# A change to a kernel

A Trainium2 kernel in raw Bass. Each change is traced through the code before it is run; then its result is given, and at the end why.

## The inputs

From the reference program:

~~~python
D_MODEL = 1024
BATCH = 1
SEQ = 512
DEPTH = 1
HEAD_DIM = 64
A_Q_HEADS = 8
A_KV_HEADS = 2
A_GROUP = A_Q_HEADS // A_KV_HEADS
B_GROUPS = ((128, 1), (512, 4), (2048, 16))
B_HEADS_PER_GROUP = 4
B_HEADS = B_HEADS_PER_GROUP * len(B_GROUPS)
GRID_W = 64
ROPE_THETA = 10000.0
Q_BLOCK = 128
N_EXPERTS = 16
EXPERT_FF = 1024
EC_CAPACITY_FACTOR = 2
NORM_EPS = 1e-6
NEG_INF = -1e30
A_Q_W = A_Q_HEADS * HEAD_DIM
A_KV_W = A_KV_HEADS * HEAD_DIM
B_W = B_HEADS * HEAD_DIM
B_OUT_W = B_HEADS_PER_GROUP * HEAD_DIM
N_IN = A_Q_W + 2 * A_KV_W + 3 * B_W + 2 * D_MODEL
kernel_name = "hybrid_gqa2drope_dilated_alibi_ecmoe"
_drawn_inputs = setup_inputs
def setup_inputs(seed: int = 0) -> dict:
    key = jax.random.key(seed)
    ks = jax.random.split(key, 16)
    f32 = jnp.float32
    nrm = lambda k, shape, fan_in: jax.random.normal(k, shape, f32) * (fan_in ** -0.5)
    gain = lambda k, shape: 1.0 + 0.02 * jax.random.normal(k, shape, f32)
    return {
        "x": jax.random.normal(ks[0], (BATCH, SEQ, D_MODEL), f32),
        "norm1_g": gain(ks[1], (DEPTH, D_MODEL)),
        "w_in": nrm(ks[2], (DEPTH, D_MODEL, N_IN), D_MODEL),
        "b_gates": 0.1 * jax.random.normal(ks[3], (DEPTH, 2 * D_MODEL), f32),
        "q_norm_g": gain(ks[4], (DEPTH, HEAD_DIM)),
        "k_norm_g": gain(ks[5], (DEPTH, HEAD_DIM)),
        "w_o_a": nrm(ks[6], (DEPTH, A_Q_W, D_MODEL), A_Q_W),
        "w_o_b": nrm(ks[7], (DEPTH, B_OUT_W, D_MODEL), B_OUT_W),
        "w_out": nrm(ks[8], (DEPTH, D_MODEL, D_MODEL), D_MODEL),
        "norm2_g": gain(ks[9], (DEPTH, D_MODEL)),
        "w_router": nrm(ks[10], (DEPTH, D_MODEL, N_EXPERTS), D_MODEL),
        "w_gate": nrm(ks[11], (DEPTH, N_EXPERTS, D_MODEL, EXPERT_FF), D_MODEL),
        "w_up": nrm(ks[12], (DEPTH, N_EXPERTS, D_MODEL, EXPERT_FF), D_MODEL),
        "w_down": nrm(ks[13], (DEPTH, N_EXPERTS, EXPERT_FF, D_MODEL), EXPERT_FF),
        "normf_g": gain(ks[14], (D_MODEL,)),
    }
def setup_inputs(seed=0):
    import zlib
    import numpy as np
    out = dict(_drawn_inputs(seed))
    spreads = {}
    factors = {'norm1_g': 7.175,
     'b_gates': 7.675,
     'q_norm_g': 8.0,
     'k_norm_g': 8.0,
     'norm2_g': 3.278,
     'normf_g': 2.876}
    for name, (base, spread) in spreads.items():
        noise = np.random.default_rng([zlib.crc32(name.encode()), seed]).standard_normal(out[name].shape)
        drawn = base * np.exp(spread * noise) if base else spread * noise
        out[name] = __import__('jax').numpy.asarray(drawn.astype(out[name].dtype))
    for name, factor in factors.items():
        out[name] = (out[name] * factor).astype(out[name].dtype)
    return out
~~~

## The kernel

This version passes the check below. Parts that the changes do not touch are left out, as marked.

~~~python
import math
from contextlib import ExitStack
import numpy as np
import concourse.bass as bass
from concourse import mybir
ALU = mybir.AluOpType
ACT = mybir.ActivationFunctionType
F32 = mybir.dt.float32
F32R = mybir.dt.float32r
AX = mybir.AxisListType.X
P = 128
SEQ = 512
D = 1024
NT = SEQ // P
KC = D // P
HD = 64
# ... lines 17 to 22 left out
NE = 16
FF = 1024
CAP = 2 * SEQ // NE
# ... lines 26 to 37 left out
RING = 4
SLOTS = 16
FIRST_PARTED, LAST_PARTED = range(8, 14), range(92, 96)
ONCE = (16, 7)
# ... lines 42 to 52 left out
def encoder_block(nc, x, norm1_g, w_in, b_gates, q_norm_g, k_norm_g, w_o_a, w_o_b, w_out, norm2_g,
# ... lines 54 to 64 left out
    def sb(name, shape, kib, dt=F32):
        return nc.alloc_sbuf_tensor_at(name, [P] + shape, dt, offset=base + int(kib * KIB))
# ... lines 67 to 76 left out
    W0 = 111.5
    x_in = sb("x_in", [NT, D], W0)
    g1_row = sb("g1_row", [D], W0 + 24)
    ones = sb("ones", [P], 76)
    rope_in = sb("rope_in", [2, NT, HD], W0 + 16)
    t1 = sb("t1", [A_HEADS + A_KV, HD], W0 + 16)
    t2 = sb("t2", [A_HEADS + A_KV, HD], W0 + 18.5)
    pT = sb("pT", [2, NT, SEQ], W0)
    probs_a = [sb(f"probs_a{i}", [SEQ], W0 + 16 + 2 * i) for i in range(3)]
    probs_b = [sb(f"probs_b{i}", [SEQ + 2 * P], W0 + at_) for i, at_ in enumerate((16, 19, 56))]
    vB = sb("vB", [NT, B_W], W0 + 22)
    vA = sb("vA", [NT, A_KV_W], W0 + 34)
    qA = sb("qA", [A_HEADS, SEQ], W0 + 36, F32R)
    kA = sb("kA", [A_KV, 2, SEQ], W0 + 52, F32R)
    dist = sb("dist", [NT, SEQ + 2 * P], W0 + 36)
    pT_dil = sb("pT_dil", [2, 2, SEQ], W0 + 48)
    q_parts = sb("q_parts", [2, A_HEADS, 2, HD], W0, F32R)
    k_parts = sb("k_parts", [2, A_KV, 3, HD], W0 + 8, F32R)
    squares = sb("squares", [D], W0 + 60)
    zA = sb("zA", [NT, A_HEADS + A_KV, HD], W0 + 60)
    qB = sb("qB", [NG, 2, SEQ], W0 + 60, F32R)
    kB = sb("kB", [2, NG, 2, SEQ], W0 + 72, F32R)
    qB_next = sb("qB_next", [2, SEQ], 105.5, F32R)
    stage_e = sb("stage_e", [2, SEQ], W0 + 60)
    m_a = sb("m_a", [SEQ], W0 + 48)
    m_b = sb("m_b", [SEQ], W0 + 50)
    mT_hi = sb("mT_hi", [KC, SEQ], W0 + 64, F32R)
    mT_lo = sb("mT_lo", [KC, SEQ], W0 + 80, F32R)
    x2 = sb("x2", [NT, D], 80)
    out_hi = sb("out_hi", [HALF_OUT, KC, P], W0, F32R)
    out_lo = sb("out_lo", [HALF_OUT, KC, P], W0 + 16, F32R)
    squares2 = sb("squares2", [D], 105.5)
# ... lines 109 to 114 left out
    slot_id = sb("slot_id", [CAP], 110)
    logit = sb("logit", [NT, NE], 110.25)
    w_rt = sb("w_rt", [KC, NE], 110.5)
    w_rt_wide = sb("w_rt_wide", [KC, 32], W0 + 28)
    four_parts = sb("four_parts", [2, P], W0 + 29)
    four_sum = sb("four_sum", [NE], W0 + 30)
    best = sb("best", [CAP], 101)
    left = sb("left", [2, SEQ // 2], 98)
    other = sb("other", [CAP], 100)
# ... lines 124 to 126 left out
    all_rows = sb("all_rows", [P], 102.5, F32R)
    same_row = sb("same_row", [2, NE, NT], 103)
    above = sb("above", [2, NE, NT], 105.5)
    within = sb("within", [2, NE, NT], 106, F32R)
# ... lines 131 to 148 stand in the diff
    xin_next = sb("xin_next", [SEQ], 102)
    xin_of = (xin_next, act[:, 0, :])
    slot_aff = sb("slot_aff", [2, 2], 109.5)
    sum_hi = sb("sum_hi", [3, D], W0, F32R)
    sum_lo = sb("sum_lo", [3, D], W0 + 16, F32R)
    ident_r = sb("ident_r", [P], W0 + 12, F32R)
# ... lines 155 to 161 stand in the diff
    ssq, rstd = small[:, 32:36], small[:, 36:40]
    neg_half = small[:, 40:80]
    ssqA, rstdA = small[:, 80:120], small[:, 120:160]
    nmax, rsum, rinv = small[:, 160:164], small[:, 164:168], small[:, 168:172]
    smax, ssum, sinv = small[:, 172:176], small[:, 176:180], small[:, 180:184]
    ssq_half = small[:, 184:192]
    gq, gk = sb("gq", [HD], W0 + 70), sb("gk", [HD], W0 + 70.25)
    with ExitStack() as ctx:
# ... lines 170 to 172 left out
        bank = [psum[:, i, :] for i in range(8)]
# ... lines 174 to 227 left out
        w_slot_in = [sem(f"w_slot_in{i}") for i in range(SLOTS + len(ONCE))]
        w_slot_used = [sem(f"w_slot_used{i}") for i in range(SLOTS + len(ONCE))]
# ... lines 230 to 266 left out
        xin_done = sem("xin_done")
# ... lines 268 to 293 left out
        g_at = {g: n for n, g in enumerate(groups)}
        bank_of = [n % 4 for n, g in enumerate(groups) if g[0] == "tok"]
# ... lines 296 to 315 left out
        def tile_summed(eng, c, p=None):
            if p is None:
                p = 2 if c == NT - 1 else 1
# ... lines 319 to 327 stand in the diff
            if m in ONCE:
                return SLOTS + ONCE.index(m)
            return (m - sum(n < m for n in ONCE)) % SLOTS
        N_PARTS = 2 * len(HALVES) * PAIRS
        tenants = [[m for m in range(N_PARTS) if place_of(m) == i] for i in range(SLOTS + len(ONCE))]
        def turn_of(m):
            return tenants[place_of(m)].index(m)
        def wait_part_used(eng, m):
            eng.wait_ge(w_slot_used[place_of(m)], turn_of(m) + 1)
        def wait_place_free(eng, m):
# ... lines 338 to 346 stand in the diff
        A_LEAD = 3
        A_FILL = [min(N_COL_A * KC, A_LEAD + 2 + (i + 1) * (N_COL_A * KC - A_LEAD - 2) // (NA - 2)) for i in range(NA)]
        B_FILL = ([2, 3, 4, 5, 6, 8, 8, 8], [3, 6, 8, 8, 11, 14, 16, 16])
        def filled_at(plan, g):
            return next(i for i, steps in enumerate(plan) if steps >= KC * (g + 1))
# ... lines 352 to 362 left out
        def sum_of(c, f):
            return bank[SUM_BANKS[c] + f] if c in SUM_BANKS else x2[:, c, SEQ * f:SEQ * f + SEQ]
        def wait_sum(eng, c, f):
            if c in SUM_BANKS:
                eng.wait_ge(scattered, 8 * (PAIRS - 1) + LAST_PIECES.index((c, f)) + 1)
            else:
                eng.wait_ge(added, 8 * (PAIRS - 1) + f + 1)
# ... lines 370 to 393 left out
        def _(sp):
            def load_x(c):
                sp.dma_start(x_in[:, c, :], x_t[:, c, :]).then_inc(x_tile_in[c], 16)
            def load_strip(n):
                s = strips[n]
                if n >= RING:
                    wait_split(sp, n - RING)
                raw = w_raw[:, n % RING]
                done = w_raw_in[n % RING]
                if s[0] == "wo":
                    cols = slice(P * s[1], P * (s[1] + 1))
                    sp.dma_start(raw[:, 0:OA, :], w_oa_k[:, :, cols]).then_inc(done, 16)
                    sp.dma_start(raw[:, OA:OA + OB, :], w_ob_k[:, :, cols]).then_inc(done, 16)
                    return
                if s[0] == "out":
                    sp.dma_start(raw, w_out_k[:, :, P * s[1]:P * (s[1] + 1)]).then_inc(done, 16)
# ... lines 410 to 413 left out
                    col = COL_BK + (s[1] * B_HPG + 2 * s[2]) * HD
                else:
                    col = {"a": COL_A, "v": COL_BV, "ga": COL_GA, "gb": COL_GB}[s[0]] + P * s[1]
# ... lines 417 to 424 stand in the diff
                wait_place_free(sp, m)
                sp.dma_start(wslot[place][:, :, :].rearrange("p k n -> p (k n)"),
                             rows_of(m // 2)[:, n * (m % 2):n * (m % 2) + n]).then_inc(w_slot_in[place], 16)
            def load_half(half):
                if parted(half):
# ... lines 430 to 439 stand in the diff
                if n == 1:
                    for c in range(1, NT):
# ... lines 442 to 464 stand in the diff
                cols = slice(SEQ * f, SEQ * f + SEQ)
                if c == 0:
                    sp.wait_ge(fin_act_done, f + 1)
                else:
                    sp.wait_ge(fin_done, sum(t > 0 for t, _ in OUT_PIECES[:n + 1]))
                sp.dma_start(out_t[:, c, cols], fin[:, c, cols]).then_inc(out_written, 16)
            sp.wait_ge(out_written, 16 * 2 * NT)
        @block.gpsimd
        def _(pool):
# ... lines 474 to 480 left out
            def two_part_power(first_sum, second_sum, into, summed, n, begun, b, counted, done, first):
                pool.tensor_scalar(first_sum, first_sum, 1.0 / D, EPS, ALU.mult, ALU.add).then_inc(begun, 1)
                pool.wait_ge(begun, b)
                pool.wait_ge(summed, n)
                pool.tensor_scalar(into, second_sum, 1.0 / D, first_sum, ALU.mult, ALU.add).then_inc(counted, 1)
                pool.wait_ge(counted, first + 1)
                pool.tensor_tensor(into, into, neg_half[:, 0:1], ALU.pow).then_inc(done, 1)
            def rstd_of_x(c):
                pool.wait_ge(sumsq_done, c + 1)
                power(ssq[:, c:c + 1], rstd[:, c:c + 1], 1, D, ms_done, rstd_done, c)
# ... lines 491 to 496 left out
            for c in range(NT):
# ... lines 498 to 503 left out
                power(ssq[:, c:c + 1], rstd[:, c:c + 1], 1, D, ms_done, rstd2, NT + c)
# ... lines 505 to 509 left out
            for n, (c, h) in enumerate(LOW_BY_POOL):
# ... lines 511 to 516 left out
            for i, c in enumerate(LAST_TILES):
                pool.wait_ge(ssq3, 2 * i + 1)
                two_part_power(ssq_half[:, 2 * c:2 * c + 1], ssq_half[:, 2 * c + 1:2 * c + 2], rstd[:, c:c + 1],
                               ssq3, 2 * i + 2, ssq3_summed, i + 1, ms_done, rstd3, 2 * NT + i)
        @block.scalar
        def _(act_):
# ... lines 523 to 530 left out
            def high_hT(c):
                act_.wait_ge(x_turned, c + 1)
                act_.activation(hT_hi[:, :, P * c:P * c + P], turned_two[c % 2], ACT.Copy).then_inc(hT_hi_done, 1)
            def split_hi(n):
# ... lines 535 to 542 left out
                raw, hi, _ = parts_of(n)
                act_.activation(hi, raw, ACT.Copy).then_inc(w_hi_done, 1)
# ... lines 545 to 555 left out
            high_hT(2)
            split_hi(2)
            high_hT(3)
            split_hi(3)
# ... lines 560 to 566 stand in the diff
            def read_tok(kind, p, c):
                n = g_at[("tok", kind, p, c)]
                src = bank[bank_of[n]][:, 0:2 * P]
                act_.wait_ge(proj_done, n + 1)
                if kind == "v":
                    act_.activation(vB[:, c, 2 * P * p:2 * P * (p + 1)], src, ACT.Copy)\
                        .then_inc(proj_read_act, 1)
                elif p < 2:
                    act_.activation(zA[:, c, 4 * p:4 * p + 4, :], src.rearrange("p (h d) -> p h d", d=HD),
                                    ACT.Copy).then_inc(proj_read_act, 1)
                else:
                    act_.activation(zA[:, c, 8:10, :], src[:, 0:P].rearrange("p (h d) -> p h d", d=HD), ACT.Copy)
                    act_.activation(vA[:, c, :], src[:, P:2 * P], ACT.Copy).then_inc(proj_read_act, 1)
            def read_turned(c):
                for b in range(3):
# ... lines 582 to 585 left out
                    if b < 2:
                        act_.activation(qA[:, 4 * b:4 * b + 4, cols], src, ACT.Copy, scale=SCALE)\
                            .then_inc(a_turned_read, 1)
                    else:
                        dst = kA[:, :, :, cols].rearrange("p k v i -> p (k v) i")
                        act_.activation(dst, src, ACT.Copy).then_inc(a_turned_read, 1)
# ... lines 592 to 610 left out
            def read_probs(u):
                head, c = divmod(u, NT)
# ... lines 613 to 616 left out
                last = act_.activation(pT[:, head % 2, :, cols],
                                       tp[(0, 3)[u % 2]][:, :].rearrange("p (k i) -> p k i", i=P), ACT.Copy)
                if u >= NA:
                    last = act_.activation(pT_dil[:, head % 2, :, cols],
                                           tp[1][:, 0:2 * P].rearrange("p (g i) -> p g i", i=P), ACT.Copy)
                last.then_inc(pT_done, 1)
            def read_o(i):
                act_.wait_ge(pv_done, i + 1)
                act_.activation(oT_hi[:, i, :], tp[2][:, :], ACT.Copy).then_inc(o_hi_done, 1)
            def high_col(g, hh):
                _, kind, grp, hp = col_groups[g]
                act_.wait_ge(proj_done, N_TOK + g + 1)
                src = bank[bank_of[N_TOK + g]]
                half = slice(HD * hh, HD * hh + HD)
# ... lines 631 to 657 left out
            for hp in range(2):
# ... lines 659 to 665 left out
                for u in range(first, end + 2):
# ... lines 667 to 681 left out
                    for g in range(2) if hp else ():
                        if u == first + filled_at(B_FILL[1], g) + 2:
                            n = g_at[("gate", 0, g)]
                            act_.wait_ge(proj_done, n + 1)
                            act_.activation(stage_e[:, g, :], bank[bank_of[n]], ACT.Copy)\
# ... lines 687 to 694 left out
            for j in range(KC):
# ... lines 696 to 710 left out
                act_.activation(mT_hi[:, j, :], m_a[:, :], ACT.Copy).then_inc(m_hi_done, 1)
            for n in range(len(strips) - RING, len(strips)):
                split_hi(n)
            def square_x2(n, c, p, cols, into):
# ... lines 715 to 717 left out
                act_.activation(squares2[:, cols], x2[:, c, cols], ACT.Square, accum_out=into).then_inc(sumsq2, 1)
            def square_tile(c):
                square_x2(c, c, None, slice(0, D), ssq[:, c:c + 1])
            def square_most(c):
                square_x2(c, c, 1, slice(0, D - 2 * P), ssq[:, c:c + 1])
            def square_rest(c):
                square_x2(c + 1, c, None, slice(D - 2 * P, D), ssq_half[:, 0:1])
            def read_h2(c):
# ... lines 726 to 728 left out
                act_.activation(h2T[:, c % 2, 0:HALF, :],
                                tp[2 * (c % 2)][:, :].rearrange("p (k i) -> p k i", i=P), ACT.Copy)\
                    .then_inc(h2T_act_done, 1)
            def route_exp(c):
                act_.wait_ge(smax_done, c + 1)
                act_.activation(logit[:, c, :], logit[:, c, :], ACT.Exp,
                                accum_out=ssum[:, c:c + 1]).then_inc(sexp_done, 1)
# ... lines 736 to 742 stand in the diff
                act_.activation(four_parts[:, :, :].rearrange("p c i -> p (c i)"), bank[logit_bank[1]][:, P:3 * P],
                                ACT.Copy).then_inc(four_parts_read, 1)
            def read_two(c):
                read_four_parts()
            for step, c in ((square_tile, 0), (square_tile, 1), (read_h2, 0), (read_h2, 1), (high_xn, 0),
# ... lines 748 to 750 left out
                step(c)
            act_.wait_ge(proj_done, len(groups))
            for n, (c, h) in enumerate(LOW_BY_POOL):
                cols = slice(SEQ * h, SEQ * h + SEQ)
                if n == 0:
                    act_.wait_ge(sumsq2, NT + 1)
                    act_.wait_ge(logits_done, NT)
# ... lines 758 to 764 stand in the diff
            def high_sum(c):
                act_.wait_ge(added, 8 * (PAIRS - 2) + 2 * c + 2)
                act_.activation(sum_hi[:, SUM_TILES.index(c), :], x2[:, c, :], ACT.Copy).then_inc(sum_hi_done, 1)
            def read_first_xin(n):
                act_.wait_ge(gathered, n + 1)
                act_.activation(xin_next[:, 2 * P * n:2 * P * n + 2 * P], bank[6 + n][:, 0:2 * P], ACT.Copy)\
                    .then_inc(xin_read, 1)
            def read_xin(p, f):
                act_.wait_ge(gathered, xin_count(p, f))
                act_.wait_ge(xin_turned, xin_count(p, f) - 2)
                act_.activation(xin_of[f][:, :], bank[6 + f][:, :], ACT.Copy).then_inc(xin_read, 1)
            def sigmoid(i):
                wait_part_used(act_, part_at(i // 2, w_gate, 1, i % 2, HALF - 1))
# ... lines 778 to 780 left out
            def read_act(i):
                act_.wait_ge(act_turned, i + 1)
                act_.activation(actT[:, i % 2, :, :],
                                bank[2 * (i % 2)][:, :].rearrange("p (k i) -> p k i", i=P),
                                ACT.Copy).then_inc(actT_done, 1)
            def high_y(p, e):
                wait_part_used(act_, part_at(p, w_down, 1, e, HALF - 1))
                if p and e == 0:
                    act_.wait_ge(added, 8 * p)
                for f in range(2):
                    act_.activation(y_hi[CAP * e:CAP * e + CAP, SEQ * f:SEQ * f + SEQ],
                                    bank[4 + e][CAP * f:CAP * f + CAP, :], ACT.Copy).then_inc(y_hi_done, 1)
# ... lines 793 to 795 left out
            for p in range(PAIRS):
                if p == PAIRS - 1:
                    act_.wait_ge(give_turned, PAIRS)
                    act_.dma_start(gf[0:1, :], normf_g).then_inc(gf_in, 16)
                    act_.activation(ident_r[:, :], ident[:, :], ACT.Copy).then_inc(ident_r_done, 1)
# ... lines 801 to 803 left out
                    for f in range(2):
                        act_.activation(gf[:, SEQ * f:SEQ * f + SEQ], bank[2 + f][:, :], ACT.Copy).then_inc(gf_done, 1)
                sigmoid(2 * p)
                if p == PAIRS - 1:
# ... lines 808 to 812 left out
                if p + 1 < PAIRS:
# ... lines 814 to 827 left out
            for f in range(2):
                cols = slice(SEQ * f, SEQ * f + SEQ)
                act_.activation(fin[:, 0, cols], fin[:, 0, cols], ACT.Copy, scale=rstd[:, 0:1]).then_inc(fin_act_done, 1)
        @block.tensor
        def _(pe):
# ... lines 833 to 855 left out
            def res_steps(p, c, k0, k1, parts_done=None):
# ... lines 857 to 863 left out
                for k in range(k0, k1):
                    if parts_done is not None:
                        pe.wait_ge(parts_done, k + 1)
                    mm = split_product(bank[bank_of[n]][:, 0:width * P], k, KC, [t[:, k, cols] for t in (mT_hi, mT_lo)],
                                       [w[:, some, k, :] for w in parts])
                if k1 == KC:
                    mm.then_inc(proj_done, 1)
            def tok_steps(group, n0, act_parts, k0, k1):
# ... lines 872 to 878 left out
                for k in range(k0, k1):
                    mm = split_product(bank[bank_of[n]][:, 0:2 * P], k, KC, [t[:, k, cols] for t in act_parts],
                                       [w[:, s:s + 2, k, :] for w in (w_hi, w_lo)])
                if k1 == KC:
                    mm.then_inc(proj_done, 1)
            def tok_group(group, n0, act_parts):
                tok_steps(group, n0, act_parts, 0, KC)
            def col_steps(group, n0, k0, k1):
# ... lines 887 to 890 left out
                for k in range(k0, k1):
                    mm = split_product(bank[bank_of[n]], k, KC, [w[:, n0 % RING, k, :] for w in (w_hi, w_lo)],
                                       [t[:, k, :] for t in (hT_hi, hT_lo)])
                if k1 == KC:
                    mm.then_inc(proj_done, 1)
# ... lines 896 to 913 left out
            def first_group(c):
# ... lines 915 to 932 left out
                for k in range(KC):
                    mm = pe.matmul(into, hT_lo[:, k, cols], w_hi[:, s:s + 2, k, :], start=False, stop=(k == KC - 1))
                mm.then_inc(proj_done, 1)
# ... lines 936 to 939 left out
            for f in range(2):
                mm = pe.matmul(bank[2 + f][:, :], ones[0:1, :], g1_row[0:1, SEQ * f:SEQ * f + SEQ],
                               start=True, stop=True)
            mm.then_inc(g1_spread, 1)
# ... lines 944 to 962 left out
            def scores_a(u):
# ... lines 964 to 966 left out
                for v in range(2):
                    mm = pe.matmul(pp[u % 3][:, :], qA[:, h, P * c:P * c + P],
                                   kA[:, h // (A_HEADS // A_KV), v, :], start=(v == 0), stop=(v == 1))
                mm.then_inc(score_done, 1)
            def scores_b(u):
# ... lines 972 to 975 left out
                for g in range(NG):
                    dst = scores_two[u % 2][:, 0:SEQ] if g == 0 else \
                        scores_two[u % 2][:, SEQ + P * (g - 1):SEQ + P * g]
                    for v in range(2):
                        keys = kB[:, head % 2, g, v, :] if g == 0 else kB[:, head % 2, g, v, cols]
                        mm = pe.matmul(dst, q_of(head // 2, head % 2, g)[:, cols], keys, start=(v == 0), stop=(v == 1))
                mm.then_inc(score_done, 1)
# ... lines 983 to 995 left out
            def values_a(i):
# ... lines 997 to 1000 left out
                for k in range(NT):
                    for hh in range(2):
                        mm = pe.matmul(tp[2][HD * hh:HD * hh + HD, :], vA[:, k, HD * kv:HD * kv + HD],
                                       pT[:, hh, k, :], start=(k == 0), stop=(k == NT - 1))
                mm.then_inc(pv_done, 1)
            def values_b(hp):
# ... lines 1007 to 1013 left out
                for g in range(1, NG):
                    for c in range(NT):
                        for hh in range(2):
                            v0 = HD * (g * B_HPG + 2 * hp + hh)
                            cols = slice(P * c, P * c + P)
                            mm = pe.matmul(tp[2][HD * hh:HD * hh + HD, cols], vB[:, c, v0:v0 + HD],
                                           pT_dil[:, hh, g - 1, cols], start=False, stop=(g == NG - 1),
                                           skip_group_check=True)
                mm.then_inc(pv_done, 1)
# ... lines 1023 to 1074 left out
            for j in range(KC):
# ... lines 1076 to 1084 left out
                for b, (k0, k1) in enumerate(((0, OA), (OA, OA + OB))):
                    for k in range(k0, k1):
                        mm = split_product(tp[2 * (j % 2) + b][:, :], k - k0, k1 - k0,
                                           [w[:, n0 % RING, k, :] for w in (w_hi, w_lo)],
                                           [t[:, k, :] for t in (oT_hi, oT_lo)])
                    mm.then_inc(branch_done, 1)
# ... lines 1091 to 1099 left out
            def route(c, k0=0, k1=KC):
# ... lines 1101 to 1104 left out
                for k in range(k0, k1):
                    mm = pe.matmul(bank[logit_bank[c]][:, 0:NE], h2T[:, c % 2, k, :], w_rt[:, k, :],
                                   start=(k == 0), stop=(k == KC - 1))
                if k1 == KC:
                    mm.then_inc(logits_done, 1)
            def route_two():
# ... lines 1111 to 1113 left out
                for k in range(KC):
                    j = k % 4
                    mm = pe.matmul(bank[logit_bank[1]][32 * j:32 * j + 32, P:3 * P], w_rt_wide[:, k, :],
                                   h2T[:, 0:2, k, :], start=(k < 4), stop=(k >= 4))
                mm.then_inc(four_parts_done, 1)
# ... lines 1119 to 1171 left out
            def gather_slots(p, into):
# ... lines 1173 to 1177 left out
                for c in range(NT):
                    mm = pe.matmul(into[:, 0:4], pick[:, c, :, :], aff_parts[:, c, 2 * p:2 * p + 2, :],
                                   start=(c == 0), stop=(c == NT - 1))
                mm.then_inc(slots_gathered, 1)
            def gather_first(c, n):
                cols = slice(2 * P * n, 2 * P * n + 2 * P)
                for part in (xn_hi, xn_lo):
                    mm = pe.matmul(bank[6 + n][:, 0:2 * P], pick[:, c, :, :], part[:, c, cols],
                                   start=(c == 0 and part is xn_hi), stop=(c == NT - 1 and part is xn_lo))
                if c == NT - 1:
                    mm.then_inc(gathered, 1)
# ... lines 1189 to 1194 left out
            def gather(p, f):
# ... lines 1196 to 1201 left out
                for c in range(NT):
                    for part in (xn_hi, xn_lo):
                        mm = pe.matmul(bank[6 + f][:, :], pick[:, c, :, :], part[:, c, cols],
                                       start=(c == 0 and part is xn_hi), stop=(c == NT - 1 and part is xn_lo))
                mm.then_inc(gathered, 1)
            def turn_xin(p, f):
                pe.wait_ge(xin_read, xin_count(p, f))
                for k in range(HALF):
                    t = pe.transpose(bank[6 + f][:, P * k:P * k + P], xin_of[f][:, P * k:P * k + P], ident[:, :])
                t.then_inc(xin_turned, 1)
            def turn_pick(p, into):
                for c in range(NT):
                    t = pe.transpose(into[:, P * c:P * c + P],
                                     pick[:, c, :, :].rearrange("p a s -> p (a s)").bitcast(F32),
# ... lines 1216 to 1247 stand in the diff
                    part = act[:, i % 2, :].rearrange("p (i k) -> p k i", k=NT)[:, k, :]
                    t = pe.transpose(bank[2 * (i % 2)][:, P * k:P * k + P], part, ident[:, :])
                t.then_inc(act_turned, 1)
            def down(p, e, between):
                pe.wait_ge(actT_done, 2 * p + e + 1)
                if p:
                    pe.wait_ge(y_lo_done, 4 * (p - 1) + 2 * e + 2)
                    if p < PAIRS - 1 or e == 0:
# ... lines 1256 to 1260 left out
                for h in range(2):
                    for k in range(HALF):
                        m = part_at(p, w_down, h, e, k)
                        if k % PART == 0:
                            wait_part_in(pe, m)
                        for f in range(2):
                            mm = pe.matmul(bank[4 + e][CAP * f:CAP * f + CAP, :],
                                           actT[:, e, k, CAP * h:CAP * h + CAP],
                                           wslot[place_of(m)][:, k % PART, SEQ * f:SEQ * f + SEQ],
                                           start=(h == 0 and k == 0), stop=(h == 1 and k == HALF - 1))
                        if k % PART == PART - 1:
                            mm.then_inc(w_slot_used[place_of(m)], 1)
                        between(HALF * h + k)
            def scatter(p, tiles):
                pe.wait_ge(give_done, p + 1)
                pe.wait_ge(y_lo_done, 4 * p + 4)
                for c in tiles:
                    for f in range(2):
                        if c >= 2:
                            pe.wait_ge(added, 8 * p + 2 * (c - 2) + f + 1)
                        elif c and p + 1 < PAIRS:
                            pe.wait_ge(xin_done, xin_count(p + 1, f))
                        for part in (y_hi, y_lo):
                            mm = pe.matmul(bank[added_bank(c, f)][:, :], give[:, p % 2, P * c:P * c + P],
                                           part[:, SEQ * f:SEQ * f + SEQ], start=(part is y_hi), stop=(part is y_lo))
                        mm.then_inc(scattered, 1)
# ... lines 1287 to 1296 left out
            def between_gates(p):
                def first(step):
                    if step == 1:
                        turn_first_xin(1)
                    if step == 3:
# ... lines 1302 to 1313 left out
            def spread_gf():
                pe.wait_ge(gf_in, 16)
                pe.wait_ge(ones_row_set, 1)
                pe.wait_ge(give_done, PAIRS)
                for f in range(2):
                    mm = pe.matmul(bank[2 + f][:, :], ones_row[0:1, :], gf[0:1, SEQ * f:SEQ * f + SEQ],
                                   start=True, stop=True)
                mm.then_inc(gf_spread, 1)
# ... lines 1322 to 1379 left out
            for n, (c, f) in enumerate(LAST_PIECES):
                pe.wait_ge(y_lo_done, 4 * (PAIRS - 1) + 2 + f + 1)
                into = sum_of(c, f) if c in SUM_BANKS else bank[4 + f]
                for part in (y_hi, y_lo):
                    mm = pe.matmul(into[:, :], give[:, (PAIRS - 1) % 2, P * c:P * c + P],
                                   part[:, SEQ * f:SEQ * f + SEQ], start=(part is y_hi and c not in SUM_BANKS),
                                   stop=(part is y_lo), skip_group_check=True)
                mm.then_inc(scattered, 1)
        @block.vector
        def _(dve):
            steps = [0]
            def settle(ins):
                ins.then_inc(dve_step, 1)
                steps[0] += 1
                dve.wait_ge(dve_step, steps[0])
# ... lines 1395 to 1485 left out
            def low_col(g, hh):
                _, kind, grp, hp = col_groups[g]
                dve.wait_ge(col_hi_done, 2 * g + hh + 1)
                src = bank[bank_of[N_TOK + g]]
                half = slice(HD * hh, HD * hh + HD)
# ... lines 1491 to 1554 left out
            for j in range(KC):
# ... lines 1556 to 1569 left out
                for b, m in enumerate((m_a, m_b)):
# ... lines 1571 to 1581 left out
            def add_residual(p, c):
# ... lines 1583 to 1587 left out
                part = x2[:, c, P * first:P * (first + width)]
                dve.tensor_tensor(part, part, bank[bank_of[n]][:, 0:P * width], ALU.add).then_inc(proj_read_dve, 1)
            def read_h2(c, n=None, k0=HALF, k1=KC):
                dve.wait_ge(x2_turned, c + 1 if n is None else n)
                if c >= 2 and k0 == HALF:
                    dve.wait_ge(logits_done, c - 1)
                dve.tensor_copy(h2T[:, c % 2, k0:k1, :],
                                tp[2 * (c % 2) + 1][:, P * (k0 - HALF):P * (k1 - HALF)]
                                .rearrange("p (k i) -> p k i", i=P)).then_inc(h2T_dve_done, 1)
            def route_max(c):
# ... lines 1598 to 1600 left out
                dve.tensor_scalar(logit[:, c, :], bank[logit_bank[c]][:, 0:NE], smax[:, c:c + 1], rstd[:, c:c + 1],
# ... lines 1602 to 1604 left out
                settle(dve.reciprocal(sinv[:, c:c + 1], ssum[:, c:c + 1]))
                dve.tensor_scalar(aff[:, c, :], logit[:, c, :], sinv[:, c:c + 1], None, ALU.mult)\
                    .then_inc(aff_done, 1)
            def low_xn(c, h):
# ... lines 1609 to 1615 stand in the diff
            dve.wait_ge(gains_in, 16 * 3)
            settle(dve.tensor_tensor(w_rt[:, :, :], w_rt[:, :, :], g2.unsqueeze(2).to_broadcast([P, KC, NE]),
                                     ALU.mult))
            for c in range(NT):
# ... lines 1620 to 1638 left out
            read_h2(3, NT, HALF, KC - 2)
# ... lines 1640 to 1653 left out
            for r in range(CAP // 8):
                eight = best[lanes, 8 * r:8 * r + 8]
                settle(dve.max(eight, row))
                if r < CAP // 8 - 1:
# ... lines 1658 to 1682 left out
            def make_pick(p, tiles=range(NT)):
                part = slice(tiles[0], tiles[-1] + 1)
                wide = [P, len(tiles), 2, CAP]
                place = slot_id[:, :].unsqueeze(1).unsqueeze(1).to_broadcast(wide)
                own = pos[:, part, 2 * p:2 * p + 2].unsqueeze(3).to_broadcast(wide)
                if p:
                    dve.wait_ge(give_turned, p)
                dve.tensor_tensor(pick[:, part, :, :], place, own, ALU.is_equal).then_inc(pick_done, 1)
            def read_first_turned(n):
# ... lines 1692 to 1694 left out
                dve.tensor_tensor(xinT[:, 2 * n:2 * n + 2, :],
                                  bank[4 + n][:, 0:2 * P].rearrange("p (k i) -> p k i", i=P), gain, ALU.mult)\
                    .then_inc(xin_done, 1)
            def read_turned_xin(p, f):
                dve.wait_ge(xin_turned, xin_count(p, f))
                gain = g2_rows[:, HALF * f:HALF * f + HALF].unsqueeze(2).to_broadcast([P, HALF, P])
                dve.tensor_tensor(xinT[:, HALF * f:HALF * f + HALF, :],
                                  bank[6 + f][:, :].rearrange("p (k i) -> p k i", i=P), gain, ALU.mult)\
                    .then_inc(xin_done, 1)
# ... lines 1704 to 1710 left out
            def read_give(p, src):
                dve.wait_ge(give_turned, p + 1)
                dve.tensor_copy(give[:, p % 2, :], src[:, :]).then_inc(give_done, 1)
            def activate(i):
# ... lines 1715 to 1718 left out
                wait_part_used(dve, part_at(i // 2, w_up, 1, i % 2, HALF - 1))
# ... lines 1720 to 1723 left out
            def low_y(p, e):
                for f in range(2):
                    dve.wait_ge(y_hi_done, 4 * p + 2 * e + f + 1)
                    rows, cols = slice(CAP * e, CAP * e + CAP), slice(SEQ * f, SEQ * f + SEQ)
                    dve.tensor_tensor(y_lo[rows, cols], bank[4 + e][CAP * f:CAP * f + CAP, :],
                                      y_hi[rows, cols].bitcast(F32), ALU.subtract).then_inc(y_lo_done, 1)
# ... lines 1730 to 1776 left out
            for f in range(2):
                part = x2[:, 2, SEQ * f:SEQ * f + SEQ]
                dve.wait_ge(scattered, 8 * (PAIRS - 1) + LAST_PIECES.index((2, f)) + 1)
# ... lines 1780 to 1791 left out
def shape_constants():
    f = np.float32
    token = NT * np.arange(P)[:, None] + np.arange(NT)[None, :]
    half = HD // 2
# ... lines 1796 to 1830 left out
~~~

## The check

Each version is built for the chip and then run in the instruction-level simulator with its race detector on. The run must end, and the outputs must be finite and agree with the reference within bounds. A version can fail by a data race, a semaphore race, a deadlock, NaN or inf, wrong values, a read of memory that it has not written, or a refusal by the build. The simulator fills memory that was never written with NaN and refuses most reads of bytes that still belong to an earlier tile.

## Change 1, to the kernel above

~~~diff
--- before.py
+++ after.py
@@ -131,18 +131,18 @@
     rank = sb("rank", [2, NE, NT], 106.5)
     HALF = KC // 2
     PART = HALF // 2
-    wide_slot = [sb(f"wslot{i}", [HALF * D], kib) for i, kib in
-                 enumerate((W0 + 32, 0, 16, W0 + 48, 32, 64, W0 + 64, W0 + 80))]
+    double_slot = [sb(f"wslot{i}", [KC * D], kib) for i, kib in enumerate((0, W0 + 64, 32, W0 + 32))]
+    wide_slot = [double_slot[(i - 1) % 8 // 2][:, HALF * D * (i % 2 == 0):][:, 0:HALF * D] for i in range(8)]
     wslot = [wide[:, PART * D * i:PART * D * (i + 1)].rearrange("p (k n) -> p k n", n=D)
              for wide in wide_slot for i in range(2)]
-    wslot += [sb(f"wslot_once{i}", [PART, D], 48 + 8 * i) for i in range(2)]
+    wslot += [sb(f"wslot_once{i}", [PART, D], 64 + 8 * i) for i in range(2)]
     xn_hi = sb("xn_hi", [NT, D], W0, F32R)
     xn_lo = sb("xn_lo", [NT, D], W0 + 16, F32R)
     xn_raw = [sb(f"xn_raw{i}", [SEQ], kib) for i, kib in enumerate((107.5, 96))]
-    y_hi = sb("y_hi", [D], 48, F32R)
-    y_lo = sb("y_lo", [D], 52, F32R)
-    give = sb("give", [2, SEQ], 56, F32R)
-    actT = sb("actT", [2, NT, P], 60)
+    y_hi = sb("y_hi", [D], 64, F32R)
+    y_lo = sb("y_lo", [D], 68, F32R)
+    give = sb("give", [2, SEQ], 72, F32R)
+    actT = sb("actT", [2, NT, P], 76)
     xinT = sb("xinT", [KC, 2 * CAP], 96)
     pick = sb("pick", [NT, 2, CAP], 100, F32R)
     act = sb("act", [2, SEQ], 105.5)
@@ -155,7 +155,7 @@
     gf = sb("gf", [D], 100)
     ones_row = sb("ones_row", [P], 111)
     fin = sb("fin", [NT, D], W0)
-    junk = sb("junk", [2, SEQ], 60)
+    junk = sb("junk", [2, SEQ], 76)
     g2 = small[:, 8:16]
     g2_rows = small[:, 192:200]
     bg = small[:, 16:32]
@@ -319,9 +319,19 @@
             eng.wait_ge(proj_read_dve, N_COL + g_at[("res", p, c)] - RES0 + 1)
         HALVES = [(w, h, e) for e in range(2) for h in range(2) for w in (w_gate, w_up)]
         HALVES += [(w_down, h, e) for e in range(2) for h in range(2)]
+        BY_MATRIX = [(w, h, e) for e in range(2) for w in (w_gate, w_up) for h in range(2)] + HALVES[8:]
         PAIRS = NE // 2
         def part_at(p, matrix, h, e, k):
-            return 2 * (len(HALVES) * p + HALVES.index((matrix, h, e))) + k // PART
+            return 2 * (len(HALVES) * p + halves_of(p).index((matrix, h, e))) + k // PART
+        def halves_of(p):
+            return BY_MATRIX if p else HALVES
+        def first_of_transfer(m):
+            half = m // 2
+            if parted(half):
+                return m
+            return 4 * (half // 2) if doubled(half) else 2 * half
+        def doubled(half):
+            return half % len(HALVES) < 8 and FIRST_PARTED.stop <= half < (PAIRS - 1) * len(HALVES)
         def parted(half):
             return half < SLOTS // 2 or half in FIRST_PARTED or half in LAST_PARTED
         def place_of(m):
@@ -338,9 +348,9 @@
             if turn_of(m):
                 eng.wait_ge(w_slot_used[place_of(m)], turn_of(m))
         def wait_part_in(eng, m):
-            if m % 2 and not parted(m // 2):
+            if first_of_transfer(m) != m:
                 return
-            own = [n for n in tenants[place_of(m)] if n <= m and (n % 2 == 0 or parted(n // 2))]
+            own = [n for n in tenants[place_of(m)] if n <= m and first_of_transfer(n) == n]
             eng.wait_ge(w_slot_in[place_of(m)], 16 * len(own))
         col_groups = [g for g in groups if g[0] == "col"]
         N_COL_A = 2 * NG + 1
@@ -417,8 +427,9 @@
                 sp.dma_start(raw, w_in_k[:, :, col:col + P]).then_inc(done, 16)
             def rows_of(half):
                 p, entry = divmod(half, len(HALVES))
-                matrix, h, e = HALVES[entry]
-                return matrix[0, 2 * p + e].rearrange("(h p k) n -> h p (k n)", h=2, p=P)[h]
+                matrix, h, e = halves_of(p)[entry]
+                order = "(h p k) n -> h p (k n)" if matrix is w_down else "(p h k) n -> h p (k n)"
+                return matrix[0, 2 * p + e].rearrange(order, h=2, p=P)[h]
             def load_part(m):
                 n = PART * D
                 place = place_of(m)
@@ -430,10 +441,24 @@
                     load_part(2 * half)
                     load_part(2 * half + 1)
                     return
+                if doubled(half):
+                    if half % 2:
+                        return
+                    for m in range(2 * half, 2 * half + 4):
+                        wait_place_free(sp, m)
+                    p, entry = divmod(half, len(HALVES))
+                    matrix, _, e = halves_of(p)[entry]
+                    place = place_of(2 * half)
+                    sp.dma_start(double_slot[place // 4][:, :],
+                                 matrix[0, 2 * p + e].rearrange("(p k) n -> p (k n)", p=P)).then_inc(w_slot_in[place], 16)
+                    return
                 wait_place_free(sp, 2 * half)
                 wait_place_free(sp, 2 * half + 1)
                 place = place_of(2 * half)
                 sp.dma_start(wide_slot[place // 2][:, :], rows_of(half)).then_inc(w_slot_in[place], 16)
+            def load_first(*places):
+                for i in places:
+                    load_part(tenants[i][0])
             load_x(0)
             for n in range(len(strips)):
                 load_strip(n)
@@ -442,23 +467,20 @@
                         load_x(c)
                 if strips[n] == ("wo", 2):
                     sp.wait_ge(pv_done, OA + OB)
-                    load_half(0)
+                    load_first(14, 15)
                 if strips[n] == ("out", D // P - 1):
                     sp.wait_ge(branch_done, 2 * KC)
                     for c in range(NT):
                         sp.dma_start(x2[:, c, :], x_t[:, c, :]).then_inc(x_again_in[c], 16)
                     sp.wait_ge(proj_done, g_at[("gate", KC - 1, 1)] + 1)
-                    load_half(1)
-            load_half(2)
+                    load_first(2, 3)
+            load_first(4, 5)
             sp.wait_ge(m_lo_done, KC)
-            load_part(6)
-            load_part(8)
+            load_first(0, 1)
             wait_split(sp, len(strips) - 1)
-            load_part(9)
-            load_part(10)
+            load_first(10, 11)
             sp.wait_ge(proj_done, len(groups))
-            for m in (7, 11, 12, 13, 14, 15, 16, 17):
-                load_part(m)
+            load_first(6, SLOTS + 1, 7, 8, 9, 12, 13, SLOTS)
             for half in range(9, len(HALVES) * PAIRS):
                 load_half(half)
             for n, (c, f) in enumerate(OUT_PIECES):
@@ -560,7 +582,7 @@
             for dst, src in ((g2, norm2_g[0]), (bg, b_gates[0])):
                 act_.dma_start(dst, src.rearrange("(k p) -> p k", p=P),
                                allow_slow_non_contiguous=True).then_inc(gains_in, 16)
-            act_.dma_start(g2_rows, norm2_g[0].rearrange("(h p k) -> p h k", h=2, p=P),
+            act_.dma_start(g2_rows, norm2_g[0].rearrange("(p h k) -> p h k", h=2, p=P),
                            allow_slow_non_contiguous=True).then_inc(gains_in, 16)
             act_.dma_start(w_rt[:, :, :], w_router[0].rearrange("(k p) e -> p k e", p=P)).then_inc(router_in, 16)
             act_.dma_start(slot_id[:, :], slots).then_inc(router_in, 16)
@@ -736,7 +758,7 @@
             def high_xn(c):
                 act_.wait_ge(rstd2, c + 1)
                 act_.activation(xn_hi[:, c, :].rearrange("p (h k i) -> p h k i", h=2, k=HALF),
-                                x2[:, c, :].rearrange("p (h i k) -> p h k i", h=2, k=HALF), ACT.Copy,
+                                x2[:, c, :].rearrange("p (i h k) -> p h k i", h=2, k=HALF), ACT.Copy,
                                 scale=rstd[:, c:c + 1]).then_inc(xn_hi_done, 1)
             def read_four_parts():
                 act_.wait_ge(four_parts_done, 1)
@@ -758,7 +780,7 @@
                 if n >= 2:
                     act_.wait_ge(xn_lo_pool, n - 1)
                 act_.activation(xn_raw[n % 2][:, :].rearrange("p (k i) -> p k i", k=HALF),
-                                x2[:, c, cols].rearrange("p (i k) -> p k i", k=HALF), ACT.Copy,
+                                x2[:, c, :].rearrange("p (i h k) -> p h k i", h=2, k=HALF)[:, h], ACT.Copy,
                                 scale=rstd[:, c:c + 1]).then_inc(xn_copied, 1)
             act_.wait_ge(aff_done, NT)
             act_.activation(aff_parts[:, :, :, 0], aff[:, :, :], ACT.Copy).then_inc(aff_hi_done, 1)
@@ -1216,32 +1238,33 @@
                                      ident[:, :])
                 t.then_inc(give_turned, 1)
             def gate_up(p, e, between):
-                for h in range(2):
-                    if p or h:
+                steps = [(n, h, k) for n in range(2) for h in range(2) for k in range(HALF)]
+                if p == 0:
+                    steps.sort(key=lambda step: step[1])
+                for step, (n, h, k) in enumerate(steps):
+                    m = part_at(p, (w_gate, w_up)[n], h, e, k)
+                    if k == 0 and (p or h):
                         pe.wait_ge(xin_done, xin_count(p, h))
-                    if h == 0 and p == PAIRS - 1 and e:
+                    if step == 0 and p == PAIRS - 1 and e:
                         pe.wait_ge(gf_done, 2)
-                    if h == 0 and p:
+                    if step == 0 and p:
                         pe.wait_ge(actT_done, 2 * p - 1 + e)
                         if e == 0:
                             pe.wait_ge(slot_aff_done, 4 * (p + 1))
                         else:
                             pe.wait_ge(give_done, p + 1)
-                    for n, w in enumerate((w_gate, w_up)):
-                        for k in range(HALF):
-                            m = part_at(p, w, h, e, k)
-                            if k % PART == 0:
-                                wait_part_in(pe, m)
-                            if m < 2 and k % PART == 0:
-                                pe.wait_ge(xin_done, m + 1)
-                            for f in range(2):
-                                mm = pe.matmul(bank[2 * e + n][CAP * f:CAP * f + CAP, :],
-                                               xinT[:, HALF * h + k, CAP * e:CAP * e + CAP],
-                                               wslot[place_of(m)][:, k % PART, SEQ * f:SEQ * f + SEQ],
-                                               start=(h == 0 and k == 0), stop=(h == 1 and k == HALF - 1))
-                            if k % PART == PART - 1:
-                                mm.then_inc(w_slot_used[place_of(m)], 1)
-                            between(2 * HALF * h + HALF * n + k)
+                    if k % PART == 0:
+                        wait_part_in(pe, m)
+                    if m < 2 and k % PART == 0:
+                        pe.wait_ge(xin_done, m + 1)
+                    for f in range(2):
+                        mm = pe.matmul(bank[2 * e + n][CAP * f:CAP * f + CAP, :],
+                                       xinT[:, HALF * h + k, CAP * e:CAP * e + CAP],
+                                       wslot[place_of(m)][:, k % PART, SEQ * f:SEQ * f + SEQ],
+                                       start=(h == 0 and k == 0), stop=(h == 1 and k == HALF - 1))
+                    if k % PART == PART - 1:
+                        mm.then_inc(w_slot_used[place_of(m)], 1)
+                    between(step)
             def turn_act(i):
                 pe.wait_ge(act_done, i + 1)
                 for k in range(NT):
@@ -1609,7 +1632,8 @@
                 dve.wait_ge(xn_hi_done, c + 1)
                 cols = slice(SEQ * h, SEQ * h + SEQ)
                 dve.scalar_tensor_tensor(xn_lo[:, c, cols].rearrange("p (k i) -> p k i", k=HALF),
-                                         x2[:, c, cols].rearrange("p (i k) -> p k i", k=HALF), rstd[:, c:c + 1],
+                                         x2[:, c, :].rearrange("p (i h k) -> p h k i", h=2, k=HALF)[:, h],
+                                         rstd[:, c:c + 1],
                                          xn_hi[:, c, cols].rearrange("p (k i) -> p k i", k=HALF).bitcast(F32),
                                          ALU.mult, ALU.subtract).then_inc(xn_lo_done, 1)
             dve.wait_ge(router_in, 16 * 2)
~~~

### Trace

1. Hunks in order.
 - Slots: four 32 KiB `double_slot`, eight `wide_slot` views, once-slots moved to 64 and 72; `y_hi`, `y_lo`, `give`, `actT` and `junk` move up 16 KiB.
 - Helpers: `BY_MATRIX`, `halves_of`, `first_of_transfer`, `doubled`; `part_at` and `wait_part_in` use them.
 - sp: `rows_of` order for gate and up, the doubled DMA, `load_first`, new first-load order.
 - Scalar: the `g2_rows` source order, the `high_xn` and `xn_raw` reads.
 - Tensor: `gate_up` as one list of 16 steps, gate before up for p ≥ 1.
 - Vector: the `low_xn` read.

2. Slot addresses. `KC * D` fp32 is 32768 bytes; `HALF * D` is 16384. `double_slot[(i - 1) % 8 // 2]` gives: i=0 double 3, second half, W0+48; i=1 at 0; i=2 at 16; i=3 at W0+64; i=4 at W0+80; i=5 at 32; i=6 at 48; i=7 at W0+32. The highest end is W0+96 = 207.5 KiB, the same end as the old wide slot 7, so there is no growth. In places: 0,1 at W0+48; 2,3 at 0; 4,5 at 16; 6,7 at W0+64; 8,9 at W0+80; 10,11 at 32; 12,13 at 48; 14,15 at W0+32; 16 at 64; 17 at 72.

3. Do the moved small buffers collide? `y_hi` 64..68 and `y_lo` 68..72 lie in once-slot 16 (m=16); `give` 72..76 and `actT` 76..80 in once-slot 17 (m=7). `x2` starts at 80. Part 16 is `w_down`, h=0, e=0, read before `high_y(0,0)` passes `wait_part_used(act_, part_at(p, w_down, 1, e, HALF - 1))`. Part 7 is the second part of (w_up, 1, 0) in `HALVES`; `actT` is written after `activate(0)` has waited for that very part and `turn_act` has run. Old pairing: once-slots at 48 and 56 under the same buffers; all moved by 16 together, and no wide slot now covers 64..80. The turn of the first pick against part 7 is on left-out lines, but the tensor order of pair 0 is unchanged (step 8).

4. Is each region free at its first load? First tenants: places 0..6 hold m=0..6, place 7 m=8, 8 m=9, up to 14 m=15, place 15 m=17, 16 m=16, 17 m=7. By address, old against new:
 - `pv_done`: W0+32 then, places 14,15 now: W0+32.
 - last gate's `proj_done`: address 0 then, places 2,3 now: 0.
 - next: 16 then, places 4,5 now: 16.
 - `m_lo_done, KC`: W0+48 then (`m_a`, `m_b`), places 0,1 now: W0+48.
 - last split: 32..48 then, places 10,11 now: 32..48.
 - all `proj_done`: 48..80 and W0+64..96 then; 6,17,7,8,9,12,13,16 now cover exactly those.
 Every region keeps its gate. The calls name 18 places, each once, hence m=0..17, and `range(9, ...)` continues with m=18.

5. Do doubled transfers hit four adjacent places? Half 14: m=28, place 26 % 16 = 10, 10 // 4 = 2, places 10..13, 32..64. Half 16: m=32, place 14, double 3: places 14,15 at W0+32 and 0,1 at W0+48. Half 18: place 2, double 0. Half 20 is entry 8 (`w_down`), so single, place 6. Half 24 (p=2): m=48, place 14. Last doubled pair 78,79: entries 6,7, m=156, place 10. Halves 84..91 fail the bound and load singly; 92..95 are parted. An even half always starts a `BY_MATRIX` pair of one matrix, h=0 then h=1.

6. Semaphore counts. `wait_part_in(28)`: tenants of place 10 are 11 and 28, both firsts, so the wait is 32; increments are 16 (m=11) and 16 (doubled). For m=29, 30, 31 `first_of_transfer` is 28, so no wait, and the tensor queue reaches them after 28. Place 12's next own transfer is counted by the same predicate, which omits 30. May a later DMA fill an earlier count? The next load at a place waits `w_slot_used`, which follows the tensor engine's wait on the earlier one. The Trainium skill's DMA page says only the full 16 means all data landed; the waits are full multiples with one transfer in flight per semaphore.

7. Can sp and the tensor engine wait on each other? Half 14 waits m=11,12,13,14 used; those are already loaded, among the first 18. Generally the doubled load waits up to part 2·half+3−16, older than itself. No cycle comes from this.

8. Tensor order. For p=0 the stable sort by `step[1]` gives gate h0, up h0, gate h1, up h1: the old order, matching `HALVES`, with the same `between` numbers. For p ≥ 1: gate h0, gate h1, up h0, up h1, which is `BY_MATRIX`, so each place's `w_slot_used` rises in m order. Start is at h=0,k=0 and stop at h=1,k=3 in each bank 2e+n, so accumulation is intact. `gf_done`, `actT_done`, `slot_aff_done` and `give_done` remain at step 0.

9. Question: for p ≥ 1 the `xin_done` wait for h=1 now stands before step 4, formerly step 8. If a hook of `gate_up(p, 0)` issued `turn_xin(p, 1)` at steps 4..7, this would hang. A mirror danger: half 0 of `xinT` is now read until step 11, so a hook turning the next pair's half 0 at steps 7..10 of `gate_up(p, 1)` would race with `read_turned_xin`. The hook schedules are left out. Printed evidence: `make_pick(p)` waits `give_turned, p`, so gathers of p+1 follow the turned pick of p; tile 1 of `scatter(p)` waits `xin_done` of p+1. These fit turning during `down(p)`, but do not prove it. The place stays open, with no shown fault.

10. Earlier `sigmoid(2p)`: it waits for gate h=1's last part, now step 7. If it writes `act[:, 0, :]`, which is also `xin_of[1]`, the reader `turn_xin(p, 1)` has finished, as step 4 waited `xin_done`. The older reader `turn_act(2p-2)` is covered by `actT_done` at step 0. It reads bank 2e while the tensor engine writes bank 2e+1: different banks. Closed.

11. Values. Gate and up rows "(p h k)": partition p holds row 8p+4h+k at step (h,k); the doubled "(p k)" puts 8p+k at k, the same. `xn_hi` column h·512+k·128+i takes x2 column 8i+4h+k; the transpose puts i on partitions. `g2_rows` gives g[8p+4h+k]. `xn_raw` and `low_xn` select `[:, h]` of the same view and subtract a matching `xn_hi`. Router weights keep "(k p)" with `g2`, and `w_down` keeps its order. Nothing mixes the two.

12. Reads of x2 by `xn_raw` and `low_xn` now span all columns. `rstd` already needs the full row, and scatter additions follow gathers that need every `xn_lo` piece. The views have at most four dims, with i stepping 8 elements within the partition, legal on both engines. A row of 8192 fp32 in the DMA is 32 KiB contiguous on both sides.

13. Weighing. Addresses, gates, counts and the feature order all close. The riskiest new access is the single wait for a 32 KiB transfer, closed by `if first_of_transfer(m) != m` with in-order parts. What remains is step 9, a hang or race only if hidden hooks turn xin inside a gate phase. A pass is forecast.

Verdict before the run: it passes the check (chance of passing: 83 in 100).

### Result

The version passed the check. It also gave the right result on a Trainium2 chip.

## Why change 1 passed

A near version read memory that it had not written, or went out of bounds:

~~~text
RuntimeError: Attempt to read data for sbuf tensor wslot5_120 (id: 77) accessed memory that's potentially conflicting with
  - double_slot5_126 (line 66, 
~~~

From that version to this one:

~~~diff
--- before.py
+++ after.py
@@ -132,7 +132,6 @@
     HALF = KC // 2
     PART = HALF // 2
-    wide_slot = [sb(f"wslot{i}", [HALF * D], kib) for i, kib in
-                 enumerate((W0 + 48, 0, 16, W0 + 64, W0 + 80, 32, 48, W0 + 32))]
-    double_slot = {i: sb(f"double_slot{i}", [KC * D], kib) for i, kib in ((7, W0 + 32), (1, 0), (3, W0 + 64), (5, 32))}
+    double_slot = [sb(f"wslot{i}", [KC * D], kib) for i, kib in enumerate((0, W0 + 64, 32, W0 + 32))]
+    wide_slot = [double_slot[(i - 1) % 8 // 2][:, HALF * D * (i % 2 == 0):][:, 0:HALF * D] for i in range(8)]
     wslot = [wide[:, PART * D * i:PART * D * (i + 1)].rearrange("p (k n) -> p k n", n=D)
              for wide in wide_slot for i in range(2)]
@@ -451,5 +450,5 @@
                     matrix, _, e = halves_of(p)[entry]
                     place = place_of(2 * half)
-                    sp.dma_start(double_slot[place // 2][:, :],
+                    sp.dma_start(double_slot[place // 4][:, :],
                                  matrix[0, 2 * p + e].rearrange("(p k) n -> p (k n)", p=P)).then_inc(w_slot_in[place], 16)
                     return
~~~

The easiest place to break was the aliasing of one 32 KiB transfer with the 8 KiB views that the matmuls read. The doubled DMA writes `double_slot[place // 4]`; `gate_up` reads `wslot[place_of(m)]`. Here `wide_slot = [double_slot[(i - 1) % 8 // 2]...]` makes the first 16 `wslot` views parts of the four tensors that the doubled DMAs fill; only the two once-slots stay separate, and no doubled load goes there. For half 14, m=28 is place 10 and 10 // 4 = 2: `double_slot[2]` at 32 KiB, whose first half is `wide_slot[5]` and second `wide_slot[6]`, places 10 to 13.

The near version had the same addresses but separate allocations: `wslot5` at 32 and `double_slot5` at 32. Its first doubled load, place 10 // 2 = 5, wrote `double_slot5`. The bytes then belonged to that tensor, and the read through `wslot5` was refused, which is the pair the message names. The reading instruction is not named; likely it is the matmul on part 28. Parted and single loads went through `wslot` or `wide_slot`, so they matched.

The deciding rule, that most reads of bytes still held by another tensor are refused, comes from the stated check and the message. The near version on a chip: not run.

The trace in hindsight. Step 2 decided most: recounted, its eight view addresses are right, and step 5's places 10, 14, 2, 6 and 14 also hold. But neither says why shared tensors matter; equal addresses alone would have cleared the near version too, and step 13 names the single wait as riskiest instead. Step 7 is false for half 14 in "waits up to part 2·half+3−16": that gives 15, while part 31 sits in place 13, whose earlier tenant is 14, as the same step lists. The conclusion stands. Step 9 rested on left-out hook schedules; the simulator pass shows no hang or race there in the check. Steps 3, 10 and 12 rested partly on left-out lines (when `give` is turned, the body of `sigmoid`, the gather waits).

To carry over. When one DMA is widened to fill several slots that are read through smaller tiles, check that writer and readers are views of one allocated tensor, since most reads under one name of bytes last written under another are refused by this simulator, even at equal offsets.
